# A change to a kernel

A Trainium2 kernel in raw Bass. Each change is traced through the code before it is run; then its result is given, and at the end why.

## The inputs

From the reference program:

~~~python
D_MODEL = 1024
BATCH = 1
SEQ = 512
DEPTH = 1
SSM_WIDTH = 512
SSM_GROUP = 16
SSM_GROUPS = SSM_WIDTH // SSM_GROUP
SSM_STATE = 64
DT_MIN = 0.001
DT_MAX = 0.1
N_HEADS = 8
N_KV_HEADS = 2
HEAD_DIM = 64
Q_PER_KV = N_HEADS // N_KV_HEADS
ATTN_WIDTH = N_HEADS * HEAD_DIM
KV_WIDTH = N_KV_HEADS * HEAD_DIM
WINDOW = 128
BLOCK = 128
SPLITS = (SSM_WIDTH,
          SSM_WIDTH + ATTN_WIDTH,
          SSM_WIDTH + ATTN_WIDTH + KV_WIDTH,
          SSM_WIDTH + ATTN_WIDTH + 2 * KV_WIDTH,
          SSM_WIDTH + ATTN_WIDTH + 2 * KV_WIDTH + D_MODEL)
IN_COLS = SSM_WIDTH + ATTN_WIDTH + 2 * KV_WIDTH + 2 * D_MODEL
N_GROUPS = 4
EXPERTS_PER_GROUP = 4
N_EXPERTS = N_GROUPS * EXPERTS_PER_GROUP
TOP_K = 2
D_EXPERT = 256
EPS = 1e-6
NEG = -1e30
kernel_name = "hybrid_s5_swa_sink_hmoe"
~~~

The reference program's inputs, by name, type and shape:

~~~text
x: float32 [1, 512, 1024]
norm_mix: float32 [1, 1024]
w_in: float32 [1, 1024, 3328]
ssm_lam_re: float32 [1, 32, 64]
ssm_lam_im: float32 [1, 32, 64]
ssm_log_dt: float32 [1, 32]
ssm_b_re: float32 [1, 32, 64, 16]
ssm_b_im: float32 [1, 32, 64, 16]
ssm_c_re: float32 [1, 32, 16, 64]
ssm_c_im: float32 [1, 32, 16, 64]
ssm_d: float32 [1, 512]
w_ssm_glu_val: float32 [1, 512, 1024]
w_ssm_glu_gate: float32 [1, 512, 1024]
q_norm: float32 [1, 64]
k_norm: float32 [1, 64]
attn_sinks: float32 [1, 8]
w_attn_up: float32 [1, 512, 1024]
w_out: float32 [1, 1024, 1024]
norm_ffn: float32 [1, 1024]
w_coarse: float32 [1, 1024, 4]
w_fine: float32 [1, 1024, 16]
w_expert_up: float32 [1, 16, 1024, 512]
w_expert_down: float32 [1, 16, 256, 1024]
~~~

## The kernel

This version passes the check below. Parts that the changes do not touch are left out, as marked.

~~~python
import math
from contextlib import ExitStack
import concourse.bass as bass
from concourse import mybir
F32 = mybir.dt.float32
F32R = mybir.dt.float32r
I32 = mybir.dt.int32
U32 = mybir.dt.uint32
ALU = mybir.AluOpType
ACT = mybir.ActivationFunctionType
AX_X = mybir.AxisListType.X
P = 128
# ... lines 13 to 19 left out
def hybrid_layer(nc, x, norm_mix, w_in, lam_re, lam_im, log_dt, b_re, b_im, c_re, c_im, d_skip,
                 w_glu_val, w_glu_gate, q_norm, k_norm, sinks, w_attn_up, w_out, norm_ffn,
                 w_coarse, w_fine, w_up, w_down, out):
    SEQ, D = x.shape[1], x.shape[2]
    DC = D // P
    TT = SEQ // P
# ... lines 26 to 29 left out
    ST = GROUPS * STATE // P
    SPC = ST // CT_
    SUB = 4
    CH = SEQ // SUB
    TCH = 2 * GCH
    HEADS, HD = sinks.shape[1], q_norm.shape[1]
    KVH = 2
    QPK = HEADS // KVH
    AW = HEADS * HD
    KW = KVH * HD
# ... lines 40 to 51 left out
    h2_rows = nc.dram_tensor("h2_rows", [SEQ, D], F32, kind="Internal").ap()
    out_rows = out[0]
    with ExitStack() as ctx:
        def sb(name, shape, dt=F32):
            return ctx.enter_context(nc.sbuf_tensor(name, shape, dt))
        def sem(name):
            return ctx.enter_context(nc.semaphore(name))
        SLOT = DC * 512
        DOWN = 2 * D
        SSM_FLOATS = 2 * 512 + 2 * 512 + 2 * SPC * (SUB + 1) * TCH + 512 + 2 * 512 + 2 * 512 + 2 * 512 + 6 * 512
        PIECE = DC * 256
        sizes = dict(raw=2 * PIECE, pair=4 * PIECE, ht=2 * SLOT, uz=CT_ * 512, qy=4 * 512, gs=SLOT, ga=SLOT, u4=ST * CH,
                     att=3 * 1024, v=TT * KW, kt=KVH * SEQ, rot=4 * SPC * CH // 2, ssm=max(SSM_FLOATS, 4 * DOWN + 6 * 256))
        arena_at = (nc.sbuf_base + 31) // 32 * 32
        front = ("raw", "pair", "ht")
# ... lines 67 to 72 left out
        def part(name, start, size, /, **dims):
            o = at[name] + start
            v = arenas[0][:, o:o + size] if name in front else arenas[1][:, o - n_front:o - n_front + size]
            if dims:
                v = v.rearrange("row (%s) -> row %s" % (" ".join(dims), " ".join(dims)),
                                **{k: d for k, d in list(dims.items())[1:]})
            return v
        def rounded(name, where, start, shape):
            return nc.alloc_sbuf_tensor_at(name, shape, F32R, offset=arena_at + 4 * (at[where] + start))
        raw = [part("raw", s * PIECE, PIECE) for s in range(2)]
        places = [("pair", 0), ("pair", 2 * PIECE), ("ht", 0), ("ht", 2 * PIECE)]
        split = rounded("split", "pair", 0, [P, 2, 2, 2, PIECE])
        q_split = rounded("q_split", "gs", 0, [P, 2, 2, PIECE])
        o_split = rounded("o_split", "ssm", 0, [P, 2, 2, PIECE])
        w_high = [split[:, s // 2, s % 2, 0] for s in range(4)] + [w[:, s, 0] for w in (q_split, o_split) for s in range(2)]
        w_low = [split[:, s // 2, s % 2, 1] for s in range(4)] + [w[:, s, 1] for w in (q_split, o_split) for s in range(2)]
        out_halves = [[w[:, :, f] for f in range(2)] for w in (o_split, split[:, 1])]
        h_high = rounded("h_high", "ht", 0, [P, DC, SEQ])
        h_low = rounded("h_low", "ht", SLOT, [P, DC, SEQ])
        m_high = rounded("m_high", "gs", 0, [P, DC, SEQ])
        m_low = rounded("m_low", "ga", 0, [P, DC, SEQ])
        down = [part("ssm", s * DOWN, DOWN, k=2, n=D) for s in range(4)]
        HALF = SLOT // 2
        up_high = [rounded(f"up_high{s}", "gs", s * HALF, [P, HALF]) for s in range(3)]
        x_in = part("gs", 0, SLOT, t=TT, d=D)
        xn = part("ga", 0, SLOT, t=TT, d=D)
        mix_gain = part("qy", 0, D)
        ffn_gain = part("kt", 0, D)
        x2 = part("uz", 0, SLOT, t=TT, d=D)
        ts_gate = part("gs", 0, SLOT, m=DC, t=SEQ)
        ta_gate = part("ga", 0, SLOT, m=DC, t=SEQ)
        uT = part("uz", 0, CT_ * 512, c=CT_, j=SUB, n=CH)
        zT = part("uz", 0, CT_ * 512, c=CT_, t=SEQ)
        qT = part("qy", 0, 4 * 512, h=4, t=SEQ)
        u4 = part("u4", 0, ST * CH, s=ST, n=CH)
        qk_raw = [part("att", 512 * i, 512, h=HEADS, d=HD) for i in range(2)]
        qk_sq = [part("att", 1024 + 512 * i, 512, h=HEADS, d=HD) for i in range(2)]
        qk_nrm = [part("att", 2048 + 512 * i, 512, h=HEADS, d=HD) for i in range(2)]
        v_tok = part("v", 0, TT * KW, t=TT, n=KW)
        kT = part("kt", 0, KVH * SEQ, g=KVH, t=SEQ)
        probs = [part("att", 1024 * i, 1024, h=QPK, k=2 * P) for i in range(2)]
        pT = part("att", 2048, 1024, f=2, h=QPK, q=P)
        def R(i):
            return part("att", i * P, P)[0:ST, :]
        o = 0
        ssm = {}
        for name, n in [("Bre", 512), ("Bim", 512), ("Cre", 512), ("Cim", 512), ("CL", 2 * SPC * (SUB + 1) * TCH), ("toep", 512), ("Ec", 512), ("Es", 512),
                        ("w1T", 1024), ("w1", 1024)] + [(f"t{i}", 512) for i in range(4)] + [("Sre", 512), ("Sim", 512)]:
            ssm[name] = (o, n)
            o += n
        def spart(name, start=0, size=None, /, **dims):
            return part("ssm", ssm[name][0] + start, size or ssm[name][1], **dims)
        Bre, Bim = (spart(n, s=ST, c=TCH) for n in ("Bre", "Bim"))
        Cre, Cim = (spart(n, s=ST, c=TCH) for n in ("Cre", "Cim"))
        NCL = SPC * (SUB + 1) * TCH
        CLre, CLim = (spart("CL", f * NCL, NCL, s=SPC, j=SUB + 1, c=TCH) for f in range(2))
        toep = spart("toep", q=SPC, n=SUB * TCH)
        Ec, Es = spart("Ec", q=SPC, n=CH), spart("Es", q=SPC, n=CH)
        w1T = spart("w1T", f=2, q=SPC, n=P)
        w1 = spart("w1", f=2, q=SPC, i=SUB, c=TCH)
        tb = [spart(f"t{i}", q=SPC, n=CH) for i in range(4)]
        Sre, Sim = spart("Sre", q=SPC, n=CH), spart("Sim", q=SPC, n=CH)
        xg = [part("raw", D * i, D) for i in range(2)]
        xgT = [part("raw", 2 * D + D * i, D, k=DC, n=P) for i in range(2)]
# ... lines 137 to 144 stand in the diff
        dn_high = [rounded("dn_high", "att", 0, [P, D])] * (NE - 1) + [rounded("dn_high_last", "ga", 0, [P, D])]
        dn_low = [rounded(f"dn_low{s}", "ssm", s * DOWN, [P, D]) for s in range(4)]
        th_e = [part("ssm", 4 * DOWN + 256 * i, 256) for i in range(2)]
        a1_e = [part("ssm", 4 * DOWN + 512 + 256 * i, 256) for i in range(2)]
        act_e = [part("ssm", 4 * DOWN + 1024 + 256 * i, 256) for i in range(2)]
        pick = [rounded(f"pick{i}", "rot", 512 * i, [P, TT, CAP])[:] for i in range(2)]
        ident = sb("ident", [P, P])
        before = sb("before", [P, P], F32R)
        ones = sb("ones", [P, P], F32R)
        slot_no = sb("slot_no", [P, CAP])
        neg_dist = sb("neg_dist", [P, 2 * P], F32R)
        dist_raw = part("rot", 0, 2 * P)
        slope_eye = rounded("slope_eye", "ga", SLOT - HEADS * P, [P, HEADS, P])
        tok_id = sb("tok_id", [P, TT])
        par_i = sb("par_i", [P, 1], I32)
        par = sb("par", [P, 3])
        half_col = sb("half_col", [P, 16])
        halfpi = sb("halfpi", [P, 1])
        d_col = sb("d_col", [P, CT_])
        qg = sb("qg", [P, 3])
        sink = sb("sink", [P, HEADS])
        ssq = sb("ssq", [P, 3 * TT])
        gain_col = sb("gain_col", [P, DC])
        rstd = sb("rstd", [P, 2 * TT])
        qss = sb("qss", [P, 2 * TT, HEADS])
        qrs = sb("qrs", [P, 2 * TT, HEADS])
        ldt = sb("ldt", [ST, 2, 2])
        prm = sb("prm", [P, 7, ST])
        b_raw = spart("Sre", 0, 512, f=2, s=ST, h=GCH)
        c_raw = spart("Sim", 0, 512, f=2, c=CT_, p=STATE)
        c_exp = part("ga", 0, 1024, f=2, c=CT_, g=2, p=STATE)
        pw = sb("pw", [P, 2, SUB + 1, ST])
        pw_down = sb("pw_down", [P, 2, SUB - 1, ST])
        e1 = sb("e1", [P, 2, 3, ST])
        sc_t = sb("sc_t", [P, 6, ST])
        et = part("rot", 0, 4 * SPC * CH // 2, f=4, s=SPC, n=CH // 2)
        weight_tmp = sb("weight_tmp", [P, SPC, SUB * TCH])
        smx = sb("smx", [P, 2, 6, QPK])
        rw = sb("rw", [P, DC, NG + NE])
        GT = TT * (NG + 1)
        beats = part("att", 0, GT * EPG * EPG, g=GT, n=EPG * EPG)
        rank = part("att", 320, GT * EPG, t=TT, g=NG + 1, e=EPG)
        lg = part("att", 400, GT * EPG, g=GT, e=EPG)
        below = part("att", 480, GT * EPG, g=GT, e=EPG)
        kept = part("att", 560, TT * NE, t=TT, e=NE)
        top = part("att", 624, GT)
        best_group = part("att", 644, TT * NG, t=TT, g=NG)
        both_sums = part("att", 660, 4 * TT, f=4, t=TT)
        chosen = rounded("chosen", "att", 704, [P, TT, NE])
        tg = rounded("tg", "att", 1024, [P, NE, TT, 4])
        pos = sb("pos", [P, NE, TT])
        flag_f = sb("flag_f", [P, 1])
        flag = sb("flag", [1, 1], I32)
        idx_all = sb("idx_all", [P, NE], U32)
        idx_half = sb("idx_half", [P, 2, NE - HALVED], U32)
        gate_all = sb("gate_all", [P, NE])
        idx = sb("idx", [P, 2], U32)
        gate = sb("gate", [P, 1])
        def bank(name):
            return ctx.enter_context(nc.psum_tensor(name, [P, 512], F32))
        pj = [bank("pj0"), bank("pj1")]
        tp = [bank("tp0"), bank("tp1")]
        sc = [bank("sc0"), bank("sc1")]
        mb = [bank("m0"), bank("m1")]
        const_ready = sem("const_ready")
        small_loaded, rows_loaded = sem("small_loaded"), sem("rows_loaded")
# ... lines 211 to 217 stand in the diff
        zy_high, zy_low = sem("zy_high"), sem("zy_low")
        m_high_done, m_low_done = sem("m_high_done"), sem("m_low_done")
        down_loaded = [sem(f"down_loaded{s}") for s in range(4)]
        sq_done = sem("sq_done")
        var_done = sem("var_done")
        rstd_done = sem("rstd_done")
        xn_done = sem("xn_done")
        pj_full, tp_full = sem("pj_full"), sem("tp_full")
        pj_free = [sem("pj_free0"), sem("pj_free1")]
        tp_free = [sem("tp_free0"), sem("tp_free1")]
        uT_done, u4_loaded = sem("uT_done"), sem("u4_loaded")
        qk_evac, qk_var, qk_rstd, qk_norm = sem("qk_evac"), sem("qk_var"), sem("qk_rstd"), sem("qk_norm")
        v_done, qT_done = sem("v_done"), sem("qT_done")
        gates_done = sem("gates_done")
        sc_full, m_ready, exp_done, p_done = (sem(n) for n in ("sc_full", "m_ready", "exp_done", "p_done"))
        slopes_done = sem("slopes_done")
        sum_ready = sem("sum_ready")
        pT_done, av_done = sem("pT_done"), sem("av_done")
        prm_act, prm_dve = sem("prm_act"), sem("prm_dve")
        rows_done, cexp_done, bbd_done = (sem(n) for n in ("rows_done", "cexp_done", "bbd_done"))
        rot_done = sem("rot_done")
        e_done = sem("e_done")
        w1_done, w1T_done, cl_done, toep_done = (sem(n) for n in ("w1_done", "w1T_done", "cl_done", "toep_done"))
        bu_full, bu_read, S_done = sem("bu_full"), sem("bu_read"), sem("S_done")
        y_full, y_evac, z_full, yv_done = (sem(n) for n in ("y_full", "y_evac", "z_full", "yv_done"))
        z_sq, z_arg, z_th, z_done = (sem(n) for n in ("z_sq", "z_arg", "z_th", "z_done"))
        mg_full, mg_act, mg_free, merged_done = (sem(n) for n in ("mg_full", "mg_act", "mg_free", "merged_done"))
        x2_done = sem("x2_done")
        n2_done, h2_scaled, h2T_done, lg_full = (sem(n) for n in ("n2_done", "h2_scaled", "h2T_done", "lg_full"))
        h2_stored = [sem(f"h2_stored{t}") for t in range(TT)]
        r_dve, r_act, r_pe = sem("r_dve"), sem("r_act"), sem("r_pe")
        route_done, flag_done = sem("route_done"), sem("flag_done")
        dve_chain, pool_chain = sem("dve_chain"), sem("pool_chain")
        pick_done, idx_full, idx_done = (sem(n) for n in ("pick_done", "idx_full", "idx_done"))
        gathered = [sem("gathered0"), sem("gathered1")]
        x2_stored, y_added = sem("x2_stored"), sem("y_added")
        half_added = [sem("half_added0"), sem("half_added1")]
        xt_full, xt_done, th_done, act_done = (sem(n) for n in ("xt_full", "xt_done", "th_done", "act_done"))
        up_high_done, up_low_done = sem("up_high_done"), sem("up_low_done")
        xt_high_done = sem("xt_high_done")
        at_full, at_done, dn_full, y_scaled = (sem(n) for n in ("at_full", "at_done", "dn_full", "y_scaled"))
        o_pick, o_idxf, o_idx, o_gath, o_xt, o_xtd, o_up = (sem(n) for n in ("o_pick", "o_idxf", "o_idx", "o_gath", "o_xt", "o_xtd", "o_up"))
        o_th, o_act, o_at, o_atd, o_dn, o_y, o_st, o_w, o_pos = (sem(n) for n in ("o_th", "o_act", "o_at", "o_atd", "o_dn", "o_y", "o_st", "o_w", "o_pos"))
        gather_turn = sem("gather_turn")
        half_used = sem("half_used")
        first_idx, shares_done = sem("first_idx"), sem("shares_done")
        dn_high_done, dn_low_done, at_low_done = (sem(n) for n in ("dn_high_done", "dn_low_done", "at_low_done"))
        pj_order, tp_order = [], []
        for t in range(TT):
            tp_order += [("h", t, f) for f in range(2)]
        pj_order += [("u", c) for c in range(CT_)]
        tp_order += [("prm",), ("ct", 0), ("ct", 1)]
        for j in range(2 * TT):
            pj_order += [("qkv", j)]
            if j >= 2:
                tp_order += [("qkt", j - 2)]
        tp_order += [("qkt", j) for j in range(2 * TT - 2, 2 * TT)]
        for i in range(2 * DC + 1):
            if i < 2 * DC:
                pj_order += [("gate", i)]
            if i % 4 == 0 and i < 2 * DC:
                tp_order += [("w", i // 4, 0), ("w", i // 4, 1)]
            if i % 4 == 2:
                tp_order += [("k", i // 4)]
            if i % 2 == 1:
                tp_order += [("pt", i // 2, f) for f in range(2 if i // 2 >= KVH else 1)]
            if i % 2 == 0 and i >= 2:
                pj_order += [("av", i // 2 - 1)]
        n_pj, n_tp = len(pj_order), len(tp_order)
        def uses(order, key):
            n = order.index(key)
            return n, n % 2, n // 2
        KV0 = SSM_W + AW
        G0 = KV0 + 2 * KW
        pieces = [("in", 0), ("in", 256), ("in", KV0), ("in", SSM_W), ("in", SSM_W + 256)] + \
                 [("in", G0 + 256 * i) for i in range(DC)] + [("merge", P * m) for m in range(DC)] + \
                 [("out", 256 * i) for i in range(D // 256)]
        NP = len(pieces)
        P_U, P_QKV, P_G, P_M, P_OUT = 0, 2, 5, 5 + DC, 5 + 2 * DC
        NOUT = NP - P_OUT
        SPLITS = {0: P_QKV + 2, TT + 1: P_G}
        def split_place(n):
            if P_QKV < n < P_G:
                return 4 + n - P_QKV - 1
# ... lines 302 to 309 stand in the diff
        def piece_size(n):
            return 3 * 512 if pieces[n][0] == "merge" else PIECE
        def piece_used(eng, n):
            if n < P_QKV:
                eng.wait_ge(pj_full, pj_order.index(("u", 2 * n + 1)) + 1)
            elif n < P_G:
                eng.wait_ge(pj_full, pj_order.index(("qkv", TT - 1 if n == P_QKV else 2 * TT - 1)) + 1)
            elif n < P_M:
                eng.wait_ge(pj_full, pj_order.index(("gate", 2 * (n - P_G) + 1)) + 1)
            elif n < P_OUT:
                eng.wait_ge(mg_full, 3 * (n - P_M + 1))
            else:
                eng.wait_ge(pj_full, n_pj + 2 * TT * ((n - P_OUT) // 2 + 1))
        UNITS = [(hf, t) for hf in range(2) for t in range(TT)]
        BY_PIECE = (0, len(UNITS) - 1)
        def out_bank(u, i):
            if u in BY_PIECE:
                return pj[i][:, 0:256]
            return pj[(u + 1) % 2][:, i * 256:(i + 1) * 256]
        def turned_bank(u, i):
            if u == BY_PIECE[1]:
                return tp[(u + i) % 2][:, 0:2 * P]
            return tp[u % 2][:, 2 * P * i:2 * P * (i + 1)]
        def low_ready(eng, n):
            eng.wait_ge(low_done, n + 1)
        def piece_loads(n):
            return sum(16 * (3 if pieces[j][0] == "merge" else 1) for j in range(n % 2, n + 1, 2))
        def split_high(n):
            nc.scalar.wait_ge(raw_loaded[n % 2], piece_loads(n))
            if n >= P_OUT + 2:
                piece_used(nc.scalar, P_OUT - 1)
            elif P_QKV < n < P_G:
                nc.scalar.wait_ge(tp_full, tp_order.index(("ct", 1)) + 1)
            elif 2 <= n < P_OUT:
                piece_used(nc.scalar, n - 4 if P_G <= n < P_G + 2 else n - 2)
            z = piece_size(n)
            nc.scalar.activation(w_high[split_place(n)][:, 0:z], raw[n % 2][:, 0:z], ACT.Copy).then_inc(high_done, 1)
        def split_low(eng, n):
            eng.wait_ge(high_done, n + 1)
            z = piece_size(n)
            s = split_place(n)
            eng.tensor_tensor(w_low[s][:, 0:z], raw[n % 2][:, 0:z], w_high[s][:, 0:z].bitcast(F32), ALU.subtract
                              ).then_inc(low_done, 1)
        def all_added(eng):
            eng.wait_ge(y_added, 16 * HALVED)
            for h in range(2):
                eng.wait_ge(half_added[h], 16 * (NE - HALVED))
        def y_bank(e, h):
            return (tp if e == NE - 1 else mb)[h][:]
        LAST_LISTS = len(LISTS) - 3
        def list_at(k):
            return 192 + 8 * k
        def piece_w(n, /, **dims):
            z = piece_size(n)
            pat = "p (%s) -> p %s" % (" ".join(dims), " ".join(dims))
            return [w[split_place(n)][:, 0:z].rearrange(pat, **dims) for w in (w_high, w_low)]
        def zy_parts(dst):
            early = slice(0, SEQ - P)
            return [(dst[:, 0:CT_ - 1, :], zT[:, 0:CT_ - 1, :]), (dst[:, CT_:, early], qT[:, :, early]),
                    (dst[:, CT_:, SEQ - P:], qT[:, :, SEQ - P:]), (dst[:, CT_ - 1, :], zT[:, CT_ - 1, :])]
        def merge_banks(m):
            return [pj[0], sc[0], mb[0]] if m % 2 == 0 else [pj[1], sc[1], mb[1]]
        def merge_tmp(m):
            return part("att", (m % 2) * 1536, 1536, f=3, t=SEQ)
        def bc(v, shape):
            return v.broadcast_to(shape)
        block = ctx.enter_context(nc.Block())
        ctx.enter_context(nc.allow_non_contiguous_dma(reason="small parameters"))
        @block.sync
        def _(sp):
            for t in range(TT):
                sp.dma_start(x_in[:, t, :], x[0, t * P:(t + 1) * P, :]).then_inc(x_loaded[t], 16)
            def load_piece(n):
                kind, c0 = pieces[n]
                if n >= 2:
                    low_ready(sp, n - 2)
                done = raw_loaded[n % 2]
                if kind == "merge":
                    v = raw[n % 2][:, 0:1536].rearrange("p (f k n) -> p f k n", f=3, k=4)
                    for f, w in enumerate((w_glu_gate, w_glu_val, w_attn_up)):
                        sp.dma_start(v[:, f], w[0, :, c0:c0 + P].rearrange("(k p) n -> p k n", p=P)).then_inc(done, 16)
                else:
                    w = w_in if kind == "in" else w_out
                    sp.dma_start(raw[n % 2].rearrange("p (k n) -> p k n", k=DC),
                                 w[0, :, c0:c0 + 256].rearrange("(k p) n -> p k n", p=P)).then_inc(done, 16)
            load_piece(0)
            load_piece(1)
            for f, m in enumerate((b_re, b_im)):
                v = m[0].rearrange("(s g) p h -> g p s h", g=2)
                for gl in range(2):
                    sp.dma_start(b_raw[gl * STATE:(gl + 1) * STATE, f], v[gl]).then_inc(small_loaded, 16)
            for f, m in enumerate((c_re, c_im)):
                sp.dma_start(c_raw[:, f], m[0].rearrange("(c g) h p -> (g h) c p", c=CT_)).then_inc(small_loaded, 16)
            sp.dma_start(d_col[:], d_skip[0].rearrange("(k p) -> p k", p=P)).then_inc(small_loaded, 16)
            for h in range(2):
                sp.dma_start(qg[h * HD:(h + 1) * HD, 0:1], q_norm[0].rearrange("(p o) -> p o", o=1)).then_inc(small_loaded, 16)
                sp.dma_start(qg[h * HD:(h + 1) * HD, 1:2], k_norm[0].rearrange("(p o) -> p o", o=1)).then_inc(small_loaded, 16)
            sp.dma_start(sink[:], sinks[0:1, :].broadcast_to([P, HEADS])).then_inc(small_loaded, 16)
            sp.dma_start(gain_col[:], norm_ffn[0].rearrange("(k p) -> p k", p=P)).then_inc(small_loaded, 16)
            sp.dma_start(rw[:, :, 0:NG], w_coarse[0].rearrange("(k p) n -> p k n", p=P)).then_inc(small_loaded, 16)
            sp.dma_start(rw[:, :, NG:NG + NE], w_fine[0].rearrange("(k p) n -> p k n", p=P)).then_inc(small_loaded, 16)
            load_piece(2)
            load_piece(3)
            load_piece(4)
            sp.wait_ge(uT_done, CT_)
            for j in range(SUB):
# ... lines 416 to 432 stand in the diff
            for i in range(4):
                load_half(i)
            piece_used(sp, P_OUT)
# ... lines 436 to 448 stand in the diff
                    sp.wait_ge(half_used, i - NH + 1)
                    load_half(i)
                if 1 <= e <= NE - 4:
                    sp.wait_ge(dn_full, e)
                    load_down(e + 3)
            sp.wait_ge(flag_done, 1)
            over = sp.value_load(flag[0:1, 0:1], min_val=0, max_val=1)
            with sp.If(over > 0):
                with sp.Fori(0, MORE) as j:
                    with sp.Fori(0, NE) as e:
                        sp.wait_ge(o_dn, j * NE + e + 1)
                        sp.dma_start(whole_up.rearrange("p (a m) -> p a m", m=2 * 512),
                                     w_up[0, bass.ds(e, 1)].rearrange("e (a p b) n -> p (e a) (b n)", p=P, b=2)).then_inc(o_w, 16)
                        sp.dma_start(down[0], w_down[0, bass.ds(e, 1)].rearrange("e (k p) n -> p (e k) n", p=P)).then_inc(o_w, 16)
                sp.wait_ge(o_st, 16 * MORE * NE)
            sp.wait_ge(x2_stored, 16 * TT)
            all_added(sp)
            for t in range(TT):
                sp.wait_ge(h2_stored[t], 16)
        @block.gpsimd
        def _(g):
            n_pool = [0]
            def link(ins):
                n_pool[0] += 1
                ins.then_inc(pool_chain, 1)
                g.wait_ge(pool_chain, n_pool[0])
            g.memset(half_col[:], -0.5).then_inc(const_ready, 1)
            g.memset(halfpi[:], math.pi / 2).then_inc(const_ready, 1)
            link(g.memset(ident[:], 0.0))
            g.affine_select(out=ident[:], in_=ident[:], compare_op=ALU.not_equal, fill=1.0, base=0,
                            pattern=[[-1, P]], channel_multiplier=1).then_inc(const_ready, 1)
            g.iota(par_i[:], pattern=[[0, 1]], base=0, channel_multiplier=1).then_inc(const_ready, 1)
            g.wait_ge(const_ready, 1)
            def inverse_root(dst, src, width, ready, n, done):
                g.wait_ge(ready, n)
                g.tensor_tensor(dst, src, half_col[:, 0:width], ALU.pow).then_inc(done, 1)
            for t in range(TT):
                inverse_root(rstd[:, t:t + 1], ssq[:, t:t + 1], 1, var_done, t + 1, rstd_done)
            link(g.memset(ones[:].bitcast(F32), 1.0))
            g.affine_select(out=before[:], in_=ones[:].bitcast(F32), compare_op=ALU.is_gt, fill=0.0, base=0,
                            pattern=[[1, P]], channel_multiplier=-1).then_inc(const_ready, 1)
            g.iota(slot_no[:], pattern=[[1, CAP]], base=-2 * SEQ, channel_multiplier=0,
                   allow_small_or_imprecise_dtypes=True).then_inc(const_ready, 1)
            g.iota(tok_id[:], pattern=[[P, TT]], base=-SEQ, channel_multiplier=1,
                   allow_small_or_imprecise_dtypes=True).then_inc(const_ready, 1)
            link(g.iota(dist_raw, pattern=[[1, 2 * P]], base=-P, channel_multiplier=-1,
                        allow_small_or_imprecise_dtypes=True))
            link(g.affine_select(out=dist_raw, in_=dist_raw, compare_op=ALU.is_ge, fill=-HIDE, base=P,
                                 pattern=[[-1, 2 * P]], channel_multiplier=1))
            g.affine_select(out=neg_dist[:], in_=dist_raw, compare_op=ALU.is_ge, fill=-HIDE, base=-1,
                            pattern=[[1, 2 * P]], channel_multiplier=-1).then_inc(const_ready, 1)
            g.wait_ge(const_ready, 8)
            def rotations(c):
                first_rotations(c)
# ... lines 503 to 549 left out
            def add_halves(e):
                rows = out_rows.rearrange("t (h d) -> (t h) d", h=2)
                for h in range(2):
# ... lines 553 to 557 left out
                    g.indirect_dma_start(rows, bass.IndirectOffsetOnAxis(idx_half[:, h, e - HALVED:e - HALVED + 1], 0),
                                         y_out[e % 2][:, h * 512:(h + 1) * 512], None, compute_op=ALU.add,
                                         bounds_check=2 * SEQ - 1, oob_is_err=False).then_inc(half_added[h], 16)
            def add_rows(e):
# ... lines 562 to 566 left out
                g.indirect_dma_start(out_rows, bass.IndirectOffsetOnAxis(idx_all[:, e:e + 1], 0), y_out[e % 2], None,
                                     compute_op=ALU.add, bounds_check=SEQ - 1, oob_is_err=False).then_inc(y_added, 16)
            for t in range(TT):
                g.wait_ge(h2_stored[t], 16)
# ... lines 571 to 584 left out
            with g.If(over > 0):
                all_added(g)
                with g.Fori(0, MORE * NE) as b:
# ... lines 588 to 593 left out
                    g.indirect_dma_start(out_rows, bass.IndirectOffsetOnAxis(idx[:, 0:1], 0), y_out[0], None,
                                         compute_op=ALU.add, bounds_check=SEQ - 1, oob_is_err=False).then_inc(o_st, 16)
        @block.scalar
        def _(act):
# ... lines 598 to 600 left out
            act.dma_start(mix_gain, norm_mix[0:1, :].broadcast_to([P, D])).then_inc(mix_gain_loaded, 16)
# ... lines 602 to 605 left out
            act.activation(R(6), R(2), ACT.Exp, scale=float(SUB)).then_inc(prm_act, 1)
            for t in range(TT):
                act.wait_ge(x_loaded[t], 16)
                act.activation(xn[:, t, :], x_in[:, t, :], ACT.Square, accum_out=ssq[:, t:t + 1]).then_inc(sq_done, 1)
# ... lines 610 to 620 left out
            act.activation(R(8), R(9), ACT.Sin, scale=-1.0, bias=halfpi[0:ST, :]).then_inc(prm_act, 1)
# ... lines 622 to 632 left out
            for j in range(2 * TT):
# ... lines 634 to 638 left out
                act.activation(qk_sq[j % 2][:, 0:W // HD, :], pj[b][:, 0:W], ACT.Square).then_inc(qk_evac, 1)
# ... lines 640 to 644 left out
            for h in range(HEADS):
                act.activation(slope_eye[:, h, :], ident[:], ACT.Copy, scale=2.0 ** (-8.0 * (h + 1) / HEADS)).then_inc(slopes_done, 1)
# ... lines 647 to 650 left out
            for i in range(2 * DC + 1):
                if i < 2 * DC:
# ... lines 653 to 655 left out
                    act.activation(dst, pj[b][:], ACT.Tanh, scale=0.5).then_inc(pj_free[b], 1)
# ... lines 657 to 698 left out
                    W = 2 * P if a >= KVH else P
                    act.wait_ge(m_ready, 2 * (a + 1))
                    if a >= 2:
                        act.wait_ge(tp_full, uses(tp_order, ("pt", a - 2, 1 if (a - 2) >= KVH else 0))[0] + 1)
                    for h in range(QPK):
                        act.activation(probs[a % 2][:, h, 0:W], sc[h % 2][:, (h // 2) * 2 * P:(h // 2) * 2 * P + W], ACT.Exp,
                                       bias=smx[:, a % 2, 1, h:h + 1],
                                       accum_out=smx[:, a % 2, 4, h:h + 1]).then_inc(exp_done, 1)
                    act.activation(smx[:, a % 2, 3, :], smx[:, a % 2, 2, :], ACT.Exp).then_inc(exp_done, 1)
                if i % 2 == 0 and i < 2 * DC:
                    a = i // 2
                    W = 2 * P if a >= KVH else P
                    act.wait_ge(sum_ready, a + 1)
                    for h in range(QPK):
                        act.activation(probs[a % 2][:, h, 0:W], probs[a % 2][:, h, 0:W], ACT.Copy,
                                       scale=smx[:, a % 2, 5, h:h + 1]).then_inc(p_done, 1)
                if i % 4 == 0 and i >= 4:
                    c = i // 4 - 1
                    act.wait_ge(yv_done, c + 1)
                    act.activation(tb[2], tb[1], ACT.Square).then_inc(z_sq, 1)
                    act.wait_ge(z_arg, c + 1)
                    act.activation(tb[2], tb[2], ACT.Tanh, scale=GELU_IN).then_inc(z_th, 1)
                if i % 4 == 3:
                    c = i // 4
                    act.wait_ge(y_full, c + 1)
                    act.activation(tb[0], mb[0][:], ACT.Copy).then_inc(y_evac, 1)
                if i % 2 == 1:
                    a = i // 2
                    if a:
                        act.wait_ge(pj_full, uses(pj_order, ("av", a - 1))[0] + 1)
                    for f in range(2 if a >= KVH else 1):
                        n, b, _ = uses(tp_order, ("pt", a, f))
                        act.wait_ge(tp_full, n + 1)
                        act.activation(pT[:, f], tp[b][:], ACT.Copy).then_inc(tp_free[b], 1)
                        act.wait_ge(tp_free[b], uses(tp_order, ("pt", a, f))[2] + 1)
                        act.sem_inc(pT_done, 1)
                    if a == NQ - 1:
                        high_zy(1, av_done, NQ - KVH)
            high_zy(3, z_done, CT_)
            def merged_high(m):
                act.wait_ge(merged_done, m + 1)
                act.activation(m_high[:, m, :], merge_tmp(m)[:, 1, :], ACT.Copy).then_inc(m_high_done, 1)
            for m in range(DC):
                split_high(P_M + m + 1)
                if m:
                    merged_high(m - 1)
                if m == DC - 1:
                    split_high(P_OUT + 1)
                act.wait_ge(mg_full, 3 * m + 2)
                if m >= 2:
                    act.wait_ge(mg_free, m - 1)
                act.activation(merge_tmp(m)[:, 0, :], merge_banks(m)[0][:], ACT.Tanh, scale=0.25).then_inc(mg_act, 1)
            merged_high(DC - 1)
            for n in range(P_OUT + 2, NP):
# ... lines 753 to 761 stand in the diff
                if t >= 2:
                    act.wait_ge(h2_stored[t - 2], 16)
                act.wait_ge(n2_done, 2 * (t + 1))
                act.wait_ge(rstd_done, TT + t + 1)
                act.activation(h2[t % 2], xg[t % 2], ACT.Copy, scale=rstd[:, TT + t:TT + t + 1]).then_inc(h2_scaled, 1)
                act.wait_ge(h2_scaled, t + 1)
                act.dma_start(h2_rows[t * P:(t + 1) * P, :], h2[t % 2]).then_inc(h2_stored[t], 16)
                act.dma_start(out_rows[t * P:(t + 1) * P, :], x2[:, t, :]).then_inc(x2_stored, 16)
            def high_up(e, h):
                i = 2 * e + h
                act.wait_ge(ring_loaded[i % NH], 16 * (i // NH + 1))
                if i >= 3:
                    act.wait_ge(half_used, i - 2)
                act.activation(up_high[i % 3][:], ring[i % NH], ACT.Copy).then_inc(up_high_done, 1)
            def high_rows(e):
                for f in range(2):
                    act.wait_ge(xt_full, e * 2 + (f + 1))
                    act.activation(xt_high[:, 4 * f:4 * f + 4, :], tp[f][:].rearrange("p (k n) -> p k n", k=4),
                                   ACT.Copy).then_inc(xt_high_done, 1)
            def turned_act(e):
                act.wait_ge(at_full, e + 1)
                act.activation(actT[e % 2][:, 1, :], sc[1][:, P:2 * P], ACT.Copy).then_inc(at_done, 1)
                act.activation(at_high[e % 2][:], sc[1][:, 0:P], ACT.Copy).then_inc(at_done, 1)
            def high_down(e):
                act.wait_ge(down_loaded[e % 4], 16 * (e // 4 + 1))
                if e == NE - 1:
                    act.wait_ge(half_used, 2 * e)
# ... lines 789 to 794 stand in the diff
                    if e >= HALVED + 2:
                        act.wait_ge(half_added[h], 16 * (e - 1 - HALVED))
                    act.wait_ge(dn_full, e + 1 + (h if e == NE - 1 else 0))
                    act.activation(y_out[b][:, h * 512:(h + 1) * 512], y_bank(e, h), ACT.Copy,
                                   scale=gate_all[:, e:e + 1]).then_inc(y_scaled, 1)
            def step(e):
                if e + 1 < NE:
                    high_up(e + 1, 0)
                if e >= 2:
                    rows_out(e - 2)
                if e >= 1:
                    high_down(e - 1)
                if e + 1 < NE:
                    high_up(e + 1, 1)
                if e >= 1:
                    turned_act(e - 1)
                if e == NE - 1:
                    high_down(e)
                    rows_out(e - 1)
                act.wait_ge(half_used, 2 * e + 2)
                act.activation(th_e[e % 2], pj[e % 2][:, 0:DE], ACT.Tanh, scale=0.5).then_inc(th_done, 1)
                if e + 1 < NE:
                    high_rows(e + 1)
            high_up(0, 0)
            high_up(0, 1)
            act.wait_ge(r_dve, 1)
            act.activation(below, below, ACT.Exp).then_inc(r_act, 1)
            high_rows(0)
            for e in range(NE):
                step(e)
            turned_act(NE - 1)
            rows_out(NE - 1)
            act.wait_ge(flag_done, 1)
            over = act.value_load(flag[0:1, 0:1], min_val=0, max_val=1)
            with act.If(over > 0):
                all_added(act)
                with act.Fori(0, MORE) as j:
                    with act.Fori(0, NE) as e:
                        act.wait_ge(o_up, j * NE + e + 1)
                        act.activation(th_e[0], pj[0][:, 0:DE], ACT.Tanh, scale=0.5).then_inc(o_th, 1)
                        act.wait_ge(o_at, j * NE + e + 1)
                        act.activation(actT[0], sc[1][:, 0:2 * P].rearrange("p (k n) -> p k n", k=2), ACT.Copy).then_inc(o_atd, 1)
                        act.wait_ge(o_dn, j * NE + e + 2)
                        for h in range(2):
                            act.activation(y_out[0][:, h * 512:(h + 1) * 512], mb[h][:], ACT.Copy,
                                           scale=gate[:, 0:1]).then_inc(o_y, 1)
                        act.wait_ge(o_st, (j * NE + e + 1) * 16)
        @block.vector
        def _(v):
            n_dve = [0]
            def mark(ins):
                n_dve[0] += 1
                ins.then_inc(dve_chain, 1)
            def settle():
                v.wait_ge(dve_chain, n_dve[0])
# ... lines 850 to 856 left out
            def gained(hf, t):
                if hf == 0 and t == 0:
# ... lines 859 to 861 left out
                if hf == 0 and t >= 2:
                    v.wait_ge(h2_scaled, t - 1)
                cols = slice(hf * 512, (hf + 1) * 512)
                v.wait_ge(x2_done, 2 * (TT * hf + t + 1))
                tt(xg[t % 2][:, cols], x2[:, t, cols], ffn_gain[:, cols], ALU.mult).then_inc(n2_done, 1)
            def variance2(t):
                v.wait_ge(sq_done, TT + TT + t + 1)
# ... lines 869 to 880 left out
            def row_piece(u, i):
                hf, t = UNITS[u]
                p_ = 2 * hf + i
                xs = x2[:, t, p_ * 256:(p_ + 1) * 256]
# ... lines 885 to 909 left out
            for t in range(TT + 2):
                if t < TT:
                    v.wait_ge(sq_done, t + 1)
                    mean_var(ssq[:, t:t + 1], D)
# ... lines 914 to 1192 left out
            for m in range(DC):
# ... lines 1194 to 1198 left out
                if m == DC - 1:
                    split_low(v, P_OUT + 1)
# ... lines 1201 to 1212 left out
            split_low(v, P_OUT + 2)
# ... lines 1214 to 1216 left out
            split_low(v, P_OUT + 3)
            turned2(1)
            for u in range(2, 2 * TT - 1):
                hf, t = UNITS[u]
                if hf:
# ... lines 1222 to 1224 left out
                if hf:
# ... lines 1226 to 1278 left out
            def low_up(e, h):
                i = 2 * e + h
                v.wait_ge(up_high_done, i + 1)
                tt(up_low[i % NH][:], ring[i % NH], up_high[i % 3][:].bitcast(F32), ALU.subtract).then_inc(up_low_done, 1)
# ... lines 1283 to 1372 left out
        def _(pe):
# ... lines 1374 to 1499 left out
            def chunk_inputs(c):
# ... lines 1501 to 1505 left out
                for q in range(SPC):
                    for f in range(2):
                        ins = pe.matmul(mb[f][:, q * P:(q + 1) * P], w1T[:, f, q, :], u4[:, c * SPC + q, :], start=True, stop=True)
                ins.then_inc(bu_full, 1)
            def chunk_outputs(c):
# ... lines 1511 to 1513 left out
                for q in range(SPC):
                    dst = yb[:, :, q * TCH:(q + 1) * TCH]
                    pe.matmul(dst, u4[:, c * SPC + q, :], toep[:, q, :], start=q == 0, stop=False, skip_group_check=True)
# ... lines 1517 to 1577 left out
            def turn_rows2(u, i):
                hf, t = UNITS[u]
# ... lines 1580 to 1584 left out
                for k in range(2):
                    c0 = hf * 512 + (2 * i + k) * P
                    ins = pe.transpose(turned_bank(u, i)[:, k * P:(k + 1) * P], x2[:, t, c0:c0 + P], ident[:])
                ins.then_inc(tp_full, 1)
            def router(u):
                hf, t = UNITS[u]
                for k in range(4):
                    if k % 2 == 0:
                        pe.wait_ge(h2T_done, 2 * u + k // 2 + 1)
                    ins = pe.matmul(sc[0][:, t * (NG + NE):(t + 1) * (NG + NE)], x2T[u % 2][:, k, :], rw[:, 4 * hf + k, :],
                                    start=u == 0 and k == 0, stop=hf == 1 and k == 3, skip_group_check=True)
                ins.then_inc(lg_full, 1)
            def out_piece(u, i, ks):
                hf, t = UNITS[u]
                w = piece_w(P_OUT + 2 * hf + i, k=DC, n=256)
# ... lines 1600 to 1605 left out
            def out_pair(u, ks):
                hf, t = UNITS[u]
                tok = slice(t * P, (t + 1) * P)
                w2 = [x.rearrange("p s (k n) -> p s k n", k=DC) for x in out_halves[hf]]
# ... lines 1610 to 1612 left out
            piece_ready(P_OUT)
            out_piece(0, 0, range(DC - 1))
            piece_ready(P_OUT + 1)
# ... lines 1616 to 1619 left out
            for u in range(1, 2 * TT - 1):
                if u == TT:
                    piece_ready(P_OUT + 2)
                    piece_ready(P_OUT + 3)
# ... lines 1624 to 1683 left out
            def up(e, ks):
                if e >= 2:
                    pe.wait_ge(act_done, e * 2 - 2)
                for k in ks:
# ... lines 1688 to 1690 left out
                    w = [x[:].rearrange("p (k n) -> p k n", k=DC // 2) for x in (up_high[i % 3], up_low[i % NH])]
# ... lines 1692 to 1808 left out
~~~

## The check

Each version is built for the chip and then run in the instruction-level simulator with its race detector on. The run must end, and the outputs must be finite and agree with the reference within bounds. A version can fail by a data race, a semaphore race, a deadlock, NaN or inf, wrong values, a read of memory that it has not written, or a refusal by the build. The simulator fills memory that was never written with NaN and refuses most reads of bytes that still belong to an earlier tile.

## Change 1, to the kernel above

~~~diff
--- before.py
+++ after.py
@@ -137,8 +137,8 @@
         x2T = [part("rot", 512 * i, 512, k=4, n=P) for i in range(2)]
         whole_up = part("pair", 0, SLOT)
         xt_high, xt_low = rounded("xt_high", "raw", 2 * D, [P, DC, P]), rounded("xt_low", "raw", 3 * D, [P, DC, P])
-        h2 = [part("u4", D * i, D) for i in range(2)]
         y_out = [part("att", 1280 + D * i, D) for i in range(2)]
+        h2 = y_out
         actT = [part("att", 1280 + 2 * D + 256 * i, 256, k=2, n=P) for i in range(2)]
         at_high = [rounded(f"at_high{i}", "att", 1280 + 2 * D + 256 * i, [P, P]) for i in range(2)]
         at_low = [rounded(f"at_low{i}", "att", 1792 + 2 * D + P * i, [P, P]) for i in range(2)]
@@ -211,7 +211,7 @@
         mix_gain_loaded, ffn_gain_loaded = sem("mix_gain_loaded"), sem("ffn_gain_loaded")
         x_loaded = [sem(f"x_loaded{t}") for t in range(TT)]
         x_again = sem("x_again")
-        ring_loaded = [sem(f"ring_loaded{s}") for s in range(12)]
+        ring_loaded = [sem(f"ring_loaded{s}") for s in range(13)]
         raw_loaded = [sem("raw_loaded0"), sem("raw_loaded1")]
         high_done, low_done = sem("high_done"), sem("low_done")
         h_high_done = sem("h_high_done")
@@ -302,8 +302,8 @@
             if n >= P_OUT:
                 return (6, 7, 2, 3)[n - P_OUT]
             return n % 2
-        slots = [(name, HALF * i) for name in ("pair", "ht") for i in range(4)] + \
-                [("ga", HALF), ("u4", 0), ("uz", 0), ("uz", HALF)]
+        slots = [("pair", HALF * i) for i in range(4)] + [("u4", 0), ("qy", 0)] + \
+                [("ht", HALF * i) for i in range(4)] + [("ga", HALF), ("uz", 0), ("uz", HALF)]
         NH = len(slots)
         ring = [part(name, o, HALF) for name, o in slots]
         up_low = [rounded(f"up_low{s}", name, o, [P, HALF]) for s, (name, o) in enumerate(slots)]
@@ -416,17 +416,20 @@
                 for q in range(SPC):
                     sp.dma_start(u4[j * TCH:(j + 1) * TCH, q::SPC, :],
                                  uT[q * TCH:(q + 1) * TCH, :, j, :]).then_inc(u4_loaded, 16)
+            def load_half(i):
+                e, h = i // 2, i % 2
+                sp.dma_start(ring[i % NH].rearrange("p (a m) -> p a m", m=2 * 512),
+                             w_up[0, e, h * 512:(h + 1) * 512, :].rearrange("(a p b) n -> p a (b n)", p=P, b=2)
+                             ).then_inc(ring_loaded[i % NH], 16)
             for n in range(5, NP):
                 if n == P_OUT:
                     sp.wait_ge(zy_low, 4)
                     sp.dma_start(ffn_gain, norm_ffn[0:1, :].broadcast_to([P, D])).then_inc(ffn_gain_loaded, 16)
                     sp.dma_start(x2[:, :, :], x[0].rearrange("(t p) d -> p t d", p=P)).then_inc(x_again, 16)
                 load_piece(n)
-            def load_half(i):
-                e, h = i // 2, i % 2
-                sp.dma_start(ring[i % NH].rearrange("p (a m) -> p a m", m=2 * 512),
-                             w_up[0, e, h * 512:(h + 1) * 512, :].rearrange("(a p b) n -> p a (b n)", p=P, b=2)
-                             ).then_inc(ring_loaded[i % NH], 16)
+                if n == P_OUT + 1:
+                    for i in range(4, 6):
+                        load_half(i)
             def load_down(e):
                 sp.dma_start(down[e % 4], w_down[0, e].rearrange("(k p) n -> p k n", p=P)).then_inc(down_loaded[e % 4], 16)
             piece_used(sp, P_OUT - 1)
@@ -436,13 +439,15 @@
             for e in range(4):
                 load_down(e)
             piece_used(sp, P_OUT + 2)
+            for i in range(6, 8):
+                load_half(i)
             for t in range(TT):
                 sp.wait_ge(h2_stored[t], 16)
             sp.wait_ge(gathered[0], 16)
-            for i in range(4, 10):
+            for i in range(8, 11):
                 load_half(i)
             sp.wait_ge(x2_stored, 16 * TT)
-            for i in range(10, 12):
+            for i in range(11, 13):
                 load_half(i)
             for e in range(NE):
                 for i in range(NH + 2 * e, min(NH + 2 * e + 2, 2 * NE)):
@@ -753,9 +758,9 @@
                 split_high(n)
             for u, (hf, t) in enumerate(UNITS):
                 act.wait_ge(x2_done, 2 * (u + 1))
-                if u >= 4:
-                    act.wait_ge(sq_done, TT + u - 3)
-                act.activation(part("att", u % 4 * 512, 512), x2[:, t, hf * 512:(hf + 1) * 512], ACT.Square, scale=D ** -0.5,
+                if u >= 2:
+                    act.wait_ge(sq_done, TT + u - 1)
+                act.activation(part("att", u % 2 * 512, 512), x2[:, t, hf * 512:(hf + 1) * 512], ACT.Square, scale=D ** -0.5,
                                accum_out=ssq[:, TT * (1 + hf) + t:TT * (1 + hf) + t + 1]).then_inc(sq_done, 1)
                 if hf == 0:
                     continue
@@ -789,6 +794,9 @@
                 act.activation(dn_high[e][:], down[e % 4][:, 0, :], ACT.Copy).then_inc(dn_high_done, 1)
             def rows_out(e):
                 b = e % 2
+                if e == 0:
+                    for t in range(TT):
+                        act.wait_ge(h2_stored[t], 16)
                 if 2 <= e < HALVED + 2:
                     act.wait_ge(y_added, 16 * (e - 1))
                 for h in range(2):
~~~

### Trace

1. Hunks, in diff order.
 - `h2` moves from the `u4` region to alias `y_out` (`att` 1280, two tiles of `D`).
 - `ring_loaded` grows from 12 to 13 semaphores.
 - `slots` is reordered and gains `("qy", 0)`. `NH` becomes 13, and `ring` and `up_low` follow.
 - `load_half` is defined earlier, and halves 4 and 5 are issued inside the piece loop at `n == P_OUT + 1`.
 - Halves 6 and 7 are issued after `piece_used(sp, P_OUT + 2)`, 8 to 10 after `gathered[0]`, and 11 and 12 after `x2_stored`.
 - The Square scratch goes from four tiles of 512 to two, and its `sq_done` wait changes.
 - `rows_out(0)` gains waits on every `h2_stored[t]`.

2. Sizes in floats per partition. `DC` = 8, so `SLOT` = 4096, `HALF` = 2048 and `PIECE` = 2048. `ST` = 32*64/128 = 16 and `CH` = 128, so `u4` holds 2048. With `CT_` = 4 (512 channels over 128 rows), `uz` holds 2048 and `qy` holds 2048. `att` is 3072, `v` 512, `kt` 1024 and `rot` 1024.

3. `h2 = y_out` covers `att` 1280 to 3328, which runs 256 floats into `v`. Does it meet the routing scratch? `tg` runs from 1024 to 1024 + 16*4*4 = 1280 and stops exactly there. `ffn_gain` is in `kt`, which starts 3584 floats after the start of `att`, so it is clear. `actT` starts at 3328. `merge_tmp` fills `att` 0 to 3072, but the first `h2` write is at u = 4, after `act.wait_ge(x2_done, ...)`, hence after output matmuls that consumed every merged chunk. `v_tok`'s readers are attention matmuls, earlier on the same PE queue, and matmuls complete in program order. These bytes are free.

4. Reuse of `h2` by `y_out`. The store `act.dma_start(h2_rows[...], h2[t % 2])` reads the tile asynchronously. The first overwrite is `rows_out(0)`, and the new `act.wait_ge(h2_stored[t], 16)` for all four t precedes it. Within the loop, t = 2 and 3 wait on `h2_stored[t - 2]`. The alias is closed by those two waits.

5. Square scratch. At unit u the previous user of the tile is unit u-2, whose increment brings `sq_done` to TT + (u-2) + 1 = TT + u - 1. That is the new wait: at u = 2 it is 5, and at u = 7 it is 10. The count is right. Units 6 and 7 now write 0 to 1024, where `lg` and `beats` live. `variance2(3)` waits for `sq_done` 12, which is all of them. The routing lines that follow are left out, so the exact order of the `lg` write is not visible.

6. Ring counts. `ring_loaded[i % NH]` is waited at `16 * (i // NH + 1)`, and 13 semaphores exist for `NH` = 13. The initial loads cover 0-3, 4-5, 6-7, 8-10 and 11-12, which is each of 13 once. For e = 0 the refill takes i = 13 and 14 after `half_used` 1 and 2, and for e = 9 it takes i = 31 alone. Nothing is skipped.

7. Slots 6 and 7 (`ht` 0 and `HALF`). `split` spans 8 pieces, so places 2 and 3 are `ht`, holding output pieces 2 and 3. `piece_used(sp, P_OUT + 2)` waits for `n_pj + 2*TT*2`, which is all 16 increments of output work. The last PE reads of `ht` precede the load.

8. Slot 4 (`u4`) at `n == P_OUT + 1`. The queue has already passed `sp.wait_ge(zy_low, 4)`, which depends on every `zT` chunk and so on `chunk_outputs` having read `u4`. `h2` no longer uses it. That slot is sound.

9. Slot 5 (`qy`) at the same point. Is `qy` idle? `qT`'s last readers are the `zy_parts` splits, finished at `zy_low` 4. However, `x2 = part("uz", 0, SLOT, t=TT, d=D)` takes 4096 floats from the start of `uz`, while `uz` is only 2048 long. `part` slices linearly from `at[name] + start`, so x2 spills 2048 floats into whatever follows.

10. What follows `uz`? The lines filling `at` are left out. In `sizes` the next key is `qy`, and other views depend on that order: `q_split` at `gs` needs 8192 and runs into `ga`, and `y_out` at `att` runs into `v`. On that order, `("uz", HALF)` and `("qy", 0)` are the same bytes. x2's rows t = 2 and t = 3 are the whole of `qy`, and slots 5 and 12 coincide. The old code held the `uz` halves back until `sp.wait_ge(x2_stored, 16 * TT)`, which fits x2 living there.

11. Timing of the collision. At n = `P_OUT` the sync queue issues `sp.dma_start(x2[:, :, :], ...).then_inc(x_again, 16)`. It then issues `load_piece(P_OUT)` and `load_piece(P_OUT + 1)`. The latter waits only for `low_ready(sp, P_OUT - 1)`, i.e. `low_done` at `P_OUT`. No printed sync line waits on `x_again`. Next comes `load_half(5)`, writing `ring[5]` = `qy`. The Trainium skill's DMA page says two DMAs are not ordered by sharing a queue; only the completion semaphore orders them. Two DMA writes to the same bytes are therefore unordered.

12. Could an unseen vector wait on `x_again` before its split of piece `P_OUT - 1` order the two writes? Even so, `row_piece` uses `x2[:, t, ...]` for t = 2 and 3 in units 2, 3, 6 and 7. Those units use output-weight pieces, and the sync queue waits for none of that work before `load_half(5)`. The ACT Squares and the store `act.dma_start(out_rows[...], x2[:, t, :])` touch the same bytes later. The load stays unordered with the residual accesses.

13. Later, slot 12 (`uz` + `HALF`) is loaded after `x2_stored` over slot 5, whose half 5 is used only at expert 2. That would be a second conflict on the same bytes, met later.

14. Ranking. The `h2` alias, the scratch and the counts hold. The early load into `qy`, on top of the residual rows of x2, has nothing ordering it and arises on every schedule. The race detector should report it before wrong values reach the output check. The remaining doubt is the unprinted arena layout. The forecast is a data race.

Verdict before the run: it fails with a data race (chance of passing: 4 in 100).

### Result

The version failed with a data race.

~~~text
RaceCondition: Single-core race (core 0)
WRITE(arena_back) without proper synchronization with prior op WRITE(arena_back) that updates x_again to 16, but this WRITE only waited on x_again >= 0. Both are SDMA packets (numbered per (queue, engine) ring, over the whole run, in the order their producers registered them): prior is packets on HWDGE queue of SP (qSPDynamicHW) engines 0,1,2,3,4,5,6,7,8,9,10,11,12,13,14,15 (#73 on engine 0); current is packets on HWDGE queue of SP (qSPDynamicHW) engines 0,1,2,3,4,5,6,7,8,9,10,11,12,13,14,15 (#77 on engine 0): same ring (engine 0), but no packet from #73 up to (not including) #77 carries DMB o [cut]
Prior Instruction I-186 :  SP DMACopy out=[dt.float32@arena_back_set:[[29952, 128], [1024, 4], [1, 1024]]] in=[dt.float32@in_x_dram_set:[[1024, 128], [131072, 4], [1, 1024]]] queue=qSPDynamicHW mode=Copy oob_is_err=True cce_op=AluOpType.bypass single_packet=False ant_dge_precooked=True  update:S[x_again]+=16
Current Instruction I-192 :  SP DMACopy out=[dt.float32@arena_back_set+2048:[[29952, 128], [1024, 2], [1, 1024]]] in=[dt.float32@in_w_expert_up_dram_set+1310720:[[1024, 128], [131072, 2], [1, 1024]]] queue=qSPDynamicHW mode=Copy oob_is_err=True cce_op=AluOpType.bypass single_packet=False ant_dge_precooked=True  update:S[ring_loaded5]+=16
~~~

## Trying a fix

Steps 10 and 11 found it: I-186 fills x2 and updates `x_again`; I-192 loads half 5 at offset 2048, x2's second half, updating `ring_loaded5`. The message is cut at "DMB o". Step 13's duplicate slot 12 needs curing too, so `("qy", 0)` must leave the ring.

~~~diff
--- before.py
+++ after.py
@@ -212,5 +212,5 @@
         x_loaded = [sem(f"x_loaded{t}") for t in range(TT)]
         x_again = sem("x_again")
-        ring_loaded = [sem(f"ring_loaded{s}") for s in range(13)]
+        ring_loaded = [sem(f"ring_loaded{s}") for s in range(12)]
         raw_loaded = [sem("raw_loaded0"), sem("raw_loaded1")]
         high_done, low_done = sem("high_done"), sem("low_done")
@@ -303,5 +303,5 @@
                 return (6, 7, 2, 3)[n - P_OUT]
             return n % 2
-        slots = [("pair", HALF * i) for i in range(4)] + [("u4", 0), ("qy", 0)] + \
+        slots = [("pair", HALF * i) for i in range(4)] + [("u4", 0)] + \
                 [("ht", HALF * i) for i in range(4)] + [("ga", HALF), ("uz", 0), ("uz", HALF)]
         NH = len(slots)
@@ -429,5 +429,5 @@
                 load_piece(n)
                 if n == P_OUT + 1:
-                    for i in range(4, 6):
+                    for i in range(4, 5):
                         load_half(i)
             def load_down(e):
@@ -440,13 +440,13 @@
                 load_down(e)
             piece_used(sp, P_OUT + 2)
-            for i in range(6, 8):
+            for i in range(5, 7):
                 load_half(i)
             for t in range(TT):
                 sp.wait_ge(h2_stored[t], 16)
             sp.wait_ge(gathered[0], 16)
-            for i in range(8, 11):
+            for i in range(7, 10):
                 load_half(i)
             sp.wait_ge(x2_stored, 16 * TT)
-            for i in range(11, 13):
+            for i in range(10, 12):
                 load_half(i)
             for e in range(NE):
~~~

The ring returns to 12 disjoint slots, loaded as 0-3, 4, 5-6, 7-9 and 10-11. Half 4 still goes early into `u4`, halves 5 and 6 into `ht` after the output matmuls, and both halves of x2 wait for `x2_stored`. `NH` drives the refills and counts. The remaining risks are left-out code that touches `u4`, and a hidden order between the two-tile Square scratch and the routing writes in `att`. Both look likely to be covered by existing waits. Chance of passing: 82 in 100.

The patched version passed the check.

The pass confirms that the reported race ends once `("qy", 0)` leaves the ring, and it shows no new fault; the patched version was not run on a chip. The patch cures the fault. It gives up the thirteenth slot and the second early load: half 5 now waits for `piece_used(sp, P_OUT + 2)`. Against change 1, half 7 also moves back behind `gathered[0]`, half 10 behind `x2_stored`, and half 12 becomes a refill. The forecast's views on other users of `u4` and on the order between the Square scratch and the routing writes rested on left-out lines, and no run tested either part alone.

## Why change 1 failed

The deciding rule is on the Trainium skill's DMA page: sharing a queue or an engine does not order two DMAs, and the ordering available is a wait on the first one's full completion count. Even within one ring, a write after an earlier write is not ordered.

Before the change, the ring named x2's bytes only as `("uz", 0)` and `("uz", HALF)`, and both were loaded after `sp.wait_ge(x2_stored, 16 * TT)`.

A chip would be harmed. Even if the two writes landed in order, the weights would replace residual rows that `row_piece` still uses (not run).

The trace in hindsight. The forecast was right. Steps 9 to 11 decided it, and they hold.

Step 10 rested on left-out arena lines, and the message's offset now confirms that `qy` follows `uz`. Step 5 left the order of the `lg` write open. The patched version keeps the two-tile scratch and the `h2` alias and passes, so the check reports nothing against them, though neither was tested alone.

The second conflict, in step 13, was never reported by a run. It cannot arise in the patched version, where no two of the 12 slots share bytes.

To carry over. When a change adds a prefetch slot in a shared arena, compare its byte range with the full length of every live view, including views longer than the region they start in. Where the bytes overlap, find the waits that order the prefetch after the completion of the view's DMA writes and of its last uses.
